# A change to a kernel

A Trainium2 kernel in raw Bass. Each change is traced through the code before it is run; then its result is given, and at the end why.

## The inputs

From the reference program:

~~~python
D_MODEL = 1024
BATCH = 1
SEQ = 1024
DEPTH = 1
MEM_LEN = 256
EXPAND = 2
D_MIX = EXPAND * D_MODEL
GLA_HEADS = 4
GLA_HEAD_K = 128
GLA_HEAD_V = 256
GLA_KEY_WIDTH = GLA_HEADS * GLA_HEAD_K
GLA_VAL_WIDTH = GLA_HEADS * GLA_HEAD_V
GLA_LOWRANK = 16
GLA_GATE_TAU = 16.0
HGRN_HEADS = 4
HGRN_HEAD_DIM = 128
HGRN_WIDTH = HGRN_HEADS * HGRN_HEAD_DIM
LB_FLOOR = 1e-30
XATTN_HEADS = 4
XATTN_HEAD_DIM = 128
XATTN_WIDTH = XATTN_HEADS * XATTN_HEAD_DIM
SPLIT_SIZES = (GLA_KEY_WIDTH, GLA_KEY_WIDTH, GLA_VAL_WIDTH, GLA_LOWRANK,
               HGRN_WIDTH, HGRN_WIDTH, HGRN_WIDTH,
               XATTN_WIDTH,
               D_MIX)
D_IN_PROJ = 6160
CHUNK = 16
NORM_EPS = 1e-6
PLE_DIM = 256
CHUNK_2 = 128
A_GROUPS = 8
A_GROUP_DIM = D_MODEL // A_GROUPS
A_WIDTH = A_GROUPS * A_GROUP_DIM
B_HEADS = 8
B_QK_DIM = 64
B_V_DIM = 2 * B_QK_DIM
B_QK_WIDTH = B_HEADS * 2 * B_QK_DIM
B_WIDTH = B_HEADS * B_V_DIM
Q_BLOCK = 128
ROPE_THETA = 10000.0
LN_EPS = 1e-5
RMS_EPS = 1e-5
def setup_inputs(seed=0):
    out = dict(first_inputs(seed))
    for name, value in second_inputs(seed + 1).items():
        if name != "x":
            out[name + "_2"] = value
    return out
def setup_inputs(seed=0):
    import zlib
    import numpy as np
    out = dict(_drawn_inputs(seed))
    spreads = {}
    factors = {'gla_b_gate': 3.449,
     'a_ln_g_2': 35.718,
     'a_ln_b_2': 64.0,
     'a_b_s_2': 8.0,
     'b_lam_q1_2': 3.693,
     'b_lam_k1_2': 8.0,
     'b_lam_q2_2': 64.0,
     'b_lam_k2_2': 64.0,
     'b_subln_g_2': 8.0}
    for name, (base, spread) in spreads.items():
        noise = np.random.default_rng([zlib.crc32(name.encode()), seed]).standard_normal(out[name].shape)
        drawn = base * np.exp(spread * noise) if base else spread * noise
        out[name] = __import__('jax').numpy.asarray(drawn.astype(out[name].dtype))
    for name, factor in factors.items():
        out[name] = (out[name] * factor).astype(out[name].dtype)
    return out
~~~

## The kernel

This version passes the check below. Parts that the changes do not touch are left out, as marked.

~~~python
from contextlib import ExitStack
import concourse.bass as bass
import concourse.mybir as mybir
import numpy as np
F32 = mybir.dt.float32
F32R = mybir.dt.float32r
I32 = mybir.dt.int32
ACT = mybir.ActivationFunctionType
ALU = mybir.AluOpType
AX = mybir.AxisListType
P = 128
TOK = 1024
D = 1024
KT = D // P
NT = TOK // P
HALF = 512
CB = 256
SLOTS = 4
# ... lines 19 to 24 left out
HEADS = 4
LEVELS = 7
CH = HALF // P
B_HEADS = 8
# ... lines 29 to 35 left out
Q1, K1, HQ, HF, XQ, GATE = 0, 512, 1024, 1536, 2048, 2560
ROWS1 = GATE + 2 * D
UA, ZA, ZB, GA, GB = 0, 1024, 2048, 3072, 4096
ROWS2 = GB + D
VA, QH, KH, VH, PG = 0, D, 2 * D, 3 * D, 4 * D
NORM, MEMN, GLAB, HLB, GLAN, HGN, XAN, SUBG, E1, E2, ROOT = 0, 8, 16, 20, 24, 26, 27, 28, 29, 30, 31
def build(nc, I, out):
    def dram(name, shape):
        return nc.dram_tensor(name, shape, F32, kind="Internal").ap()
    feat1 = dram("feat1", [ROWS1, TOK])
    tok1 = dram("tok1", [TOK, 1536])
# ... lines 47 to 50 left out
    feat2 = dram("feat2", [ROWS2, TOK])
    tok2 = dram("tok2", [TOK, 5 * D])
    ybT = dram("ybT", [D, TOK])
    prodA = dram("prodA", [D, TOK])
    prodB = dram("prodB", [D, TOK])
    ctx = ExitStack()
    with ctx:
# ... lines 58 to 61 left out
        ident = sb("ident", [P, P])
# ... lines 63 to 68 left out
        small = sb("small", [P, 64])
        at_hi = sb("at_hi", [P, KT, TOK], F32R)
        at_lo = sb("at_lo", [P, KT, TOK], F32R)
        w_raw = sb("w_raw", [P, 2, KT, CB])
        w_hi = [sb(f"w_hi{b}", [P, KT, CB], F32R) for b in range(2)]
        w_lo = [sb(f"w_lo{b}", [P, KT, CB], F32R) for b in range(2)]
# ... lines 75 to 111 left out
            X = sb("X", [P, NT, D], F32, own)
# ... lines 113 to 131 left out
        with ExitStack() as own:
            dq = sb("da_q", [P, NT, 2, 2, 32], F32, own)
            dk = sb("da_k", [P, NT, 2, 2, 32], F32, own)
            dtq = sb("da_tq", [P, 4, NT, 2, 32], F32, own)
            dtk = sb("da_tk", [P, 4, NT, 2, 32], F32, own)
            dqT = sb("da_qT", [P, TOK], F32, own)
            dkT = sb("da_kT", [P, TOK], F32, own)
            dv = sb("da_v", [P, NT, P], F32, own)
            dp = sb("da_p", [P, 2, TOK], F32, own)
            da = sb("da_a", [P, TOK], F32, own)
            daT = sb("da_aT", [P, NT, P], F32, own)
            dg = sb("da_gate", [P, TOK], F32, own)
            dy = sb("da_y", [P, TOK], F32, own)
            don = sb("da_on", [P, 2, P], F32, own)
            djunk = sb("da_junk", [P, P], F32, own)
# ... lines 147 to 156 left out
        ps_a = bank(2, 2)
        ps_b = bank(4, 2)
        ps_6, ps_7 = bank(6)[:, 0, :], bank(7)[:, 0, :]
# ... lines 160 to 165 left out
        def give_credits(eng, engine):
            for s, credit in credits.get(engine, []):
                eng.sem_inc(s, credit)
        w_loaded = [sem("w_loaded0"), sem("w_loaded1")]
        w_high = sem("w_high")
        w_split = credited("w_split", "pool", 2)
        tile_done = credited("tile_done", "pe", 8)
        tile_out = credited("tile_out", "act", 2)
        stored = [credited(f"stored{n}", "act", 16) for n in range(SLOTS)]
# ... lines 175 to 185 left out
        def phase_end(eng, n):
            eng.drain().then_inc(phase, 1)
            eng.wait_ge(phase, 5 * n)
        def root(pool, to, of, eps, sem_, between):
            shape = list(of.shape)
            pool.tensor_tensor(to, of, cols[:, eps:eps + 1].broadcast_to(shape), ALU.add).then_inc(sem_, 1)
            pool.wait_ge(sem_, between)
# ... lines 193 to 301 stand in the diff
                with act.Fori(0, s.n // 2) as it:
                    for b in range(2):
# ... lines 304 to 326 stand in the diff
        scaled, mem_tp, mem_ev, mem_prod, mem_out = (
            sem(n) for n in ("scaled", "mem_tp", "mem_ev", "mem_prod", "mem_out"))
        def p0_sp(sp):
            sp.dma_start(mem_in[:], I["mem"].rearrange("(t p) d -> p t d", p=P)).then_inc(mem_ld, 16)
            for to, of in ((ident, "ident"), (cols, "cols"), (causal, "causal"), (w_up, "w_up")):
                sp.dma_start(to[:], I[of]).then_inc(consts_in, 16)
            for n in range(2):
                sp.dma_start(w_mem[:, n, :, :].rearrange("p k n -> p (k n)"),
# ... lines 335 to 341 stand in the diff
                             I["w_mem"][(n + 2) * P:(n + 3) * P, :]).then_inc(memw_ld[n], 16)
        def p0_act(act):
            junk = stage[:].rearrange("p (a b) n -> p a (b n)", a=2)
            for t in range(MT + NT):
# ... lines 346 to 348 left out
                nc.scalar.activation(junk[:, t % 2], mem_in[:, t, :] if t < MT else x0[:, t - MT, :], ACT.Square,
                                     scale=D ** -0.5, accum_out=small[:, t:t + 1]).then_inc(ss_done, 1)
            act.wait_ge(consts_in, 64)
            for k in range(KT):
                act.wait_ge(mem_tp, k + 1)
                nc.scalar.activation(mem_t[:, k, :], ps_fill[k % 4][:, 0:MEM], ACT.Copy,
                                     scale=cols[:, MEMN + k:MEMN + k + 1]).then_inc(mem_ev, 1)
            for n in range(2 * KT):
                act.wait_ge(fill_tp, n + 1)
                nc.scalar.activation(at_hi[:, n % KT, n // KT * HALF:(n // KT + 1) * HALF], ps_fill[n % 4], ACT.Copy,
                                     scale=cols[:, NORM + n % KT:NORM + n % KT + 1]).then_inc(fill_hi, 1)
            for b in range(2):
                act.wait_ge(w_loaded[b], 16)
                nc.scalar.activation(w_hi[b][:], w_raw[:, b, :, :], ACT.Copy).then_inc(w_high, 1)
        def p0_dve(dve):
# ... lines 364 to 368 left out
            for n in range(8):
                dve.wait_ge(mem_prod, n + 1)
                if n < 4:
                    to, of = mkT[:, n, :], ps_6 if n % 2 == 0 else ps_7
                else:
                    blk, t = (n - 4) // 2, n % 2
                    to, of = mv[:, t, blk * CB:(blk + 1) * CB], ps_6 if n % 2 == 0 else ps_7
# ... lines 376 to 382 left out
        def p0_pe(pe):
# ... lines 384 to 393 left out
            for n in range(8):
                blk = n // 2
# ... lines 396 to 861 left out
        def fill_high(act, loads):
            for k in range(KT):
                act.wait_ge(fill_in[k % 2], 16 * ((loads + k) // 2 + 1))
                nc.scalar.activation(at_hi[:, k, :], fill[:, k % 2, :], ACT.Copy).then_inc(fill_hi, 1)
# ... lines 866 to 870 left out
        def p4_sp(sp):
            sp.dma_start(X[:], I["x"].rearrange("(t p) d -> p t d", p=P)).then_inc(x_in, 16)
# ... lines 873 to 875 left out
            all_products(sp, gemm_out[0])
            fill_load(sp, mixT[D:2 * D, :], FILLED1, KT)
            gemm_sp(sp, gemm_out[1])
            for t in range(NT):
                sp.wait_ge(n_scaled, t + 1)
                sp.dma_start(x2_dram[t * P:(t + 1) * P, :], X[:, t, :]).then_inc(x2_st, 16)
            sp.wait_ge(x2_st, 16 * NT)
        def p4_act(act):
            fill_high(act, 0)
            gemm_act(act, gemm_out[0])
# ... lines 886 to 892 stand in the diff
                nc.scalar.activation(xj[:], X[:, t, :], ACT.Square, scale=D ** -0.5,
                                     accum_out=small[:, t:t + 1]).then_inc(n_ss, 1)
            for n in range(2 * KT):
                act.wait_ge(fill_tp, 2 * KT + n + 1)
                nc.scalar.activation(at_hi[:, n % KT, n // KT * HALF:(n // KT + 1) * HALF], ps_fill[n % 4],
                                     ACT.Copy).then_inc(fill_hi, 1)
        def p4_dve(dve):
            fill_low(dve, FILLED0)
            dve.wait_ge(x_in, 16)
            gemm_dve_add(dve, gemm_out[0])
# ... lines 903 to 911 left out
            for n in range(2 * KT):
                k, h = n % KT, n // KT
                dve.wait_ge(fill_hi, FILLED2 + n + 1)
                part = slice(h * HALF, (h + 1) * HALF)
# ... lines 916 to 932 left out
        def p7_sp(sp):
# ... lines 934 to 938 left out
            with sp.Fori(0, NT) as it:
                row = sp.snap(it * P)
# ... lines 941 to 994 left out
        d_const, d_in, d_in_v = sem("d_const"), sem("d_in"), sem("d_in_v")
        d_tab, d_taba = sem("d_tab"), sem("d_taba")
        d_rq = sem("d_rq")
        d_rk = sem("d_rk")
        d_tq, d_tk = sem("d_tq"), sem("d_tk")
        d_eq = credited("d_eq", "act", 1)
        d_ek = credited("d_ek", "dve", 1)
# ... lines 1002 to 1004 left out
        d_e = credited("d_e", "act", 2)
        d_a = credited("d_a", "dve", 1)
        d_at = credited("d_at", "pe", 1)
        d_ate = credited("d_ate", "act", 1)
        d_o = credited("d_o", "pe", 1)
        d_ss, d_rs = sem("d_ss"), sem("d_rs")
        d_on = credited("d_on", "dve", 1)
        d_F = credited("d_F", "pe", 2)
        d_y = credited("d_y", "dve", 1)
        d_st = credited("d_st", "act", 16)
        DSCALE = DK ** -0.5
        AT_GROUPS = sum((qb + 4) // 4 for qb in range(NT))
        def p8_sp(sp):
# ... lines 1018 to 1034 stand in the diff
            for n, (a, b) in enumerate(((x1, c), (x2, s), (x2, c), (x1, s))):
                eng.tensor_tensor(tmp[:, n], a, b, ALU.mult).then_inc(done, 1)
            eng.wait_ge(done, it * 6 + 4)
            eng.tensor_tensor(x1, tmp[:, 0], tmp[:, 1], ALU.subtract).then_inc(done, 1)
# ... lines 1039 to 1050 stand in the diff
            turns = dang[:, 1]
            link(dve, nc.vector.tensor_tensor(dang[:, 0], dpos[:].rearrange("p (t o) -> p t o", o=1).broadcast_to([P, NT, 32]),
                                              dfr[:].broadcast_to([P, NT, 32]), ALU.mult))
            for n in range(2):
                shift = 0.25 if n == 0 else 0.0
                to = dcs[:, n, :, 0, :]
                link(dve, nc.vector.tensor_scalar(turns, dang[:, 0], 1 / (2 * np.pi), shift, ALU.mult, ALU.add))
                link(dve, nc.vector.tensor_scalar(turns, turns, ROUND, None, ALU.add))
                link(dve, nc.vector.tensor_scalar(turns, turns, ROUND, None, ALU.subtract))
                link(dve, nc.vector.scalar_tensor_tensor(to, turns, -TWO_PI_HI, dang[:, 0], ALU.mult, ALU.add))
# ... lines 1061 to 1066 left out
            nc.vector.tensor_reduce(dlam[:, 0:2], dlv[:, 0:4:2, :], AX.X, ALU.add).then_inc(d_tab, 1)
# ... lines 1068 to 1071 left out
            with dve.Fori(0, B_HEADS) as it:
                dve.wait_ge(d_in, it * 32 + 32)
                rope(dve, dq, dtq, d_rq, it)
                dve.wait_ge(d_tk, it + 1)
                nc.vector.tensor_copy(dkT[:], ps_b[:].rearrange("p a n -> p (a n)")).then_inc(d_ek, 1)
                scores_max(dve, it, 0)
                for qb in range(NT):
                    n = (qb + 1) * P
                    dve.wait_ge(d_e, it * 16 + (2 * qb + 4))
                    nc.vector.reciprocal(small[:, 8:10], small[:, 4:6]).then_inc(d_x, 1)
# ... lines 1082 to 1086 left out
                    dve.wait_ge(d_at, it * AT_GROUPS + (sum((q + 4) // 4 for q in range(qb)) + 1))
                    nc.vector.scalar_tensor_tensor(da[:, 0:n], dp[:, 0, 0:n], small[:, 8:9], dp[:, 1, 0:n], ALU.mult,
                                                   ALU.add).then_inc(d_a, 1)
                    if qb < NT - 1:
                        scores_max(dve, it, qb + 1)
                    dve.wait_ge(d_rs, it * 16 + (2 * qb + 2))
                    dve.wait_ge(d_F, it * 8 + (qb + 1))
                    nc.vector.tensor_scalar(don[:, qb % 2, :], ps_7[:, 0:P], small[:, 13:14], None, ALU.mult).then_inc(d_on, 1)
                    if qb == 0:
                        dve.wait_ge(d_in_v, it * 32 + 32)
                        dve.wait_ge(d_st, it * 16 + 16)
                    dve.wait_ge(d_F, it * 8 + (qb + 3))
                    tok = slice(qb * P, (qb + 1) * P)
                    nc.vector.scalar_tensor_tensor(dy[:, tok], ps_7[:, P:2 * P], dlam[:, 6:7], dg[:, tok], ALU.mult,
                                                   ALU.mult).then_inc(d_y, 1)
        def scores_max(dve, it, qb):
            for m, ps in enumerate((ps_a, ps_b)):
# ... lines 1104 to 1109 left out
                nc.vector.reduce_max(small[:, m:m + 1], flat[:, 0:(qb + 1) * P], AX.X).then_inc(d_x, 1)
                dve.wait_ge(d_x, x + 2)
                nc.vector.tensor_scalar(small[:, 2 + m:3 + m], small[:, m:m + 1], -DSCALE, None, ALU.mult).then_inc(d_nm, 1)
        def p8_act(act):
            act.wait_ge(d_tab, 1)
            for n in range(2):
# ... lines 1116 to 1144 stand in the diff
            for m, ps in enumerate((ps_a, ps_b)):
                act.wait_ge(d_nm, it * 16 + (2 * qb + m + 1))
                n = (qb + 1) * P
                nc.scalar.activation(dp[:, m, 0:n], ps[:].rearrange("p a n -> p (a n)")[:, 0:n], ACT.Exp,
# ... lines 1149 to 1188 stand in the diff
                pe.wait_ge(d_e, it * 16 + (2 * qb + m + 1))
                rows = slice(m * DK, (m + 1) * DK)
                for a in range(0, n, HALF):
                    w = min(HALF, n - a)
                    last = nc.tensor.matmul(ps[:, a // HALF, 0:w], dqT[rows, qb * P:(qb + 1) * P], dkT[rows, a:a + w],
                                            start=True, stop=True)
                last.then_inc(d_s, 1)
# ... lines 1196 to 1198 left out
        def p9_sp(sp):
# ... lines 1200 to 1209 left out
            sp.dma_start(X[:], x2_dram.rearrange("(t p) d -> p t d", p=P)).then_inc(x_in, 16)
# ... lines 1211 to 1238 left out
        def p9_act(act):
# ... lines 1240 to 1242 left out
            for k in range(KT):
                act.wait_ge(m_sum, 2 * k + 2)
                nc.scalar.activation(at_hi[:, k, :], fill[:, k % 2, :], ACT.Copy).then_inc(fill_hi, 1)
            gemm_act(act, gemm_last)
        def p9_dve(dve):
# ... lines 1248 to 1261 left out
            for t in range(NT):
                dve.wait_ge(p_prod, t + 1)
                dve.wait_ge(pg_in, 16 * (t + 1))
                link(dve, nc.vector.tensor_tensor(fill[:, t % 2, :], ps_a[:].rearrange("p a n -> p (a n)"),
                                                  fill[:, t % 2, :], ALU.mult))
                nc.vector.scalar_tensor_tensor(X[:, t, :], X[:, t, :], ALPHA, fill[:, t % 2, :], ALU.mult,
                                               ALU.add).then_inc(p_out, 1)
# ... lines 1269 to 1275 stand in the diff
                    last = nc.vector.bn_stats(st[:, 6 * n:6 * n + 6], X[:, t, n * HALF:(n + 1) * HALF])
                link(dve, last)
                nc.vector.bn_aggr(small[:, 0:2], st).then_inc(n_var, 1)
                dve.wait_ge(n_root, 2 * t + 2)
                link(dve, nc.vector.tensor_scalar(X[:, t, :], X[:, t, :], small[:, 0:1], small[:, 2:3], ALU.subtract, ALU.mult))
                link(dve, nc.vector.tensor_tensor(X[:, t, :], X[:, t, :], bc[:, 0, :], ALU.mult))
                nc.vector.tensor_tensor(X[:, t, :], X[:, t, :], bc[:, 1, :], ALU.add).then_inc(n_out, 1)
        block = ctx.enter_context(nc.Block())
        @block.sync
        def _(sp):
# ... lines 1286 to 1294 left out
            p4_sp(sp)
            phase_end(sp, 5)
# ... lines 1297 to 1306 stand in the diff
        def _(pool):
            give_credits(pool, "pool")
            p0_pool(pool)
            phase_end(pool, 1)
            low_of(pool, gemm1)
# ... lines 1312 to 1316 left out
            low_of(pool, gemm_out[0] + gemm_out[1])
            for t in range(NT):
                pool.wait_ge(n_ss, t + 1)
                root(pool, small[:, 16 + t:17 + t], small[:, t:t + 1], E1, n_rs, 2 * t + 1)
# ... lines 1321 to 1330 stand in the diff
            for t in range(NT):
                pool.wait_ge(n_var, t + 1)
                root(pool, small[:, 2:3], small[:, 1:2], E2, n_root, 2 * t + 1)
        @block.scalar
        def _(act):
# ... lines 1336 to 1343 left out
            phase_end(act, 4)
            p4_act(act)
# ... lines 1346 to 1356 stand in the diff
        def _(dve):
            give_credits(dve, "dve")
# ... lines 1359 to 1364 left out
            p3_dve(dve)
            phase_end(dve, 4)
# ... lines 1367 to 1375 stand in the diff
        def _(pe):
            give_credits(pe, "pe")
# ... lines 1378 to 1384 left out
            phase_end(pe, 4)
            p4_pe(pe)
# ... lines 1387 to 1395 stand in the diff
    k, n = w.shape
    kt = k // P
    return np.ascontiguousarray(w.reshape(kt, P, n // width, width).transpose(2, 1, 0, 3)).reshape(n // width * P, kt * width)
def columns(v):
    return v.reshape(-1, P).T
def level_masks():
    j, i = np.arange(P)[:, None], np.arange(P)[None, :]
    masks = [(j // (2 * s) == i // (2 * s)) & (j % (2 * s) < s) & (i % (2 * s) >= s) for s in (P >> (n + 1) for n in range(LEVELS))]
    return np.stack(masks + [i == j], 1).astype(np.float32).reshape(P, -1)
def kernel(**inputs):
    import concourse.bacc as bacc
    from concourse.bass_utils import run_bass_kernel_spmd
# ... lines 1408 to 1422 stand in the diff
        "final_norm": a["final_norm_w"],
        "pT": a["p_2"][0, 0].T, "w_ple": a["w_ple_2"][0],
        "positions": a["positions_2"][0].reshape(NT, P).T,
# ... lines 1426 to 1428 left out
        "lam": np.concatenate([a[f"b_lam_{n}_2"][0] for n in ("q1", "k1", "q2", "k2")]),
        "ln_g": a["ln_g_2"][0], "ln_b": a["ln_b_2"][0],
        "ident": np.eye(P, dtype=np.float32),
# ... lines 1432 to 1438 left out
    feed, I = {}, {}
# ... lines 1440 to 1442 left out
        I[name] = nc.dram_tensor(f"in_{name}", v.shape, mybir.dt.from_np(v.dtype), kind="ExternalInput").ap()
# ... lines 1444 to 1447 left out
~~~

## The check

Each version is built for the chip and then run in the instruction-level simulator with its race detector on. The run must end, and the outputs must be finite and agree with the reference within bounds. A version can fail by a data race, a semaphore race, a deadlock, NaN or inf, wrong values, a read of memory that it has not written, or a refusal by the build. The simulator fills memory that was never written with NaN and refuses most reads of bytes that still belong to an earlier tile.

## Change 1, to the kernel above

~~~diff
--- before.py
+++ after.py
@@ -193,109 +193,112 @@
             pool.tensor_tensor(to, to, cols[:, ROOT:ROOT + 1].broadcast_to(shape), ALU.pow).then_inc(sem_, 1)
         class Segment:
             g, u = 0, 0
-            def __init__(self, w, blk, n, form, func, dest, at, scale=1.0):
-                self.w, self.blk, self.n, self.form, self.func = w, blk, n, form, func
-                self.dest, self.at, self.scale = dest, at, scale
-                self.g0, self.u0 = Segment.g, Segment.u
+            def __init__(self, n, form, func, dest, at, scale=1.0):
+                self.n, self.form, self.func, self.dest, self.at, self.scale = n, form, func, dest, at, scale
+                self.place(Segment.g, Segment.u, 2, 0)
                 Segment.g += n
                 Segment.u += n if func is not None else 0
+                self.u_end = Segment.u
+            def place(self, g, u, stride, it0):
+                self.first, self.stride = g, stride
+                self.g0, self.u0, self.at0 = g - it0 * stride, u - it0 * stride, self.at - it0 * 2 * CB
+        def alternate(segs, it0):
+            g, u = segs[0].first, segs[0].u0
+            for n, s in enumerate(segs):
+                s.place(g + 2 * n, u + 2 * n, 2 * len(segs), it0)
+            return segs
         Segment.g = Segment.u = 0
         gemm1 = [
-            Segment(I["w1"], 0, 2, "F", ACT.Copy, feat1, Q1, P ** -0.5),
-            Segment(I["w1"], 2, 2, "F", ACT.Copy, feat1, K1),
-            Segment(I["w1"], 8, 4, "F", ACT.Copy, feat1, HQ),
-            Segment(I["w1"], 4, 4, "T", ACT.Copy, tok1, 0),
-            Segment(I["w1"], 12, 2, "T", ACT.Copy, tok1, D),
-            Segment(I["w1"], 14, 2, "F", ACT.Copy, feat1, XQ),
-            Segment(I["w1"], 16, 8, "F", ACT.Silu, feat1, GATE),
+            Segment(2, "F", ACT.Copy, feat1, Q1, P ** -0.5),
+            Segment(2, "F", ACT.Copy, feat1, K1),
+            Segment(4, "F", ACT.Copy, feat1, HQ),
+            Segment(4, "T", ACT.Copy, tok1, 0),
+            Segment(2, "T", ACT.Copy, tok1, D),
+            Segment(2, "F", ACT.Copy, feat1, XQ),
+            Segment(8, "F", ACT.Silu, feat1, GATE),
         ]
-        gemm_out = [[Segment(I["w_out1"], 4 * h, 4, "T", None, None, 0)] for h in range(2)]
+        gemm_out = [[Segment(4, "T", None, None, 0)] for h in range(2)]
         gemm2 = [
-            Segment(I["w2"], 12, 12, "T", ACT.Copy, tok2, QH),
-            Segment(I["w2"], 4, 4, "T", ACT.Gelu, tok2, VA),
-            Segment(I["w2"], 0, 4, "F", ACT.Gelu, feat2, UA),
-            Segment(I["w2"], 8, 4, "F", ACT.Silu, feat2, ZA),
-            Segment(I["w2"], 24, 4, "F", ACT.Silu, feat2, ZB),
-            Segment(I["w2"], 28, 8, "F", ACT.Sigmoid, feat2, GA),
-            Segment(I["w_pg"], 0, 4, "T", ACT.Sigmoid, tok2, PG),
+            Segment(12, "T", ACT.Copy, tok2, QH),
+            Segment(4, "F", ACT.Silu, feat2, ZB),
         ]
-        gemm_a = [Segment(I["w_ba"], 0, 4, "F", ACT.Copy, prodA, 0)]
-        gemm_b = [Segment(I["w_bb"], 0, 4, "F", ACT.Copy, prodB, 0)]
-        gemm_last = [Segment(I["w_out2"], 0, 2, "T", None, None, 0),
-                     Segment(I["w_out2"], 2, 2, "T", None, None, 2 * CB)]
-        every = gemm1 + gemm_out[0] + gemm_out[1] + gemm2 + gemm_a + gemm_b + gemm_last
-        def load_blocks(sp, s, first, last):
-            if first == last:
-                return
-            with sp.Fori(first, last) as it:
-                for b in range(2):
-                    row = sp.snap((it * 2 + (s.blk + b)) * P)
-                    sp.wait_ge(w_split, it * 2 + (s.g0 + b + 1))
-                    sp.dma_start(w_raw[:, b, :, :].rearrange("p k n -> p (k n)"),
-                                 s.w[bass.ds(row, P), :]).then_inc(w_loaded[b], 16)
+        beside_attention = (
+            (0, 2, alternate([Segment(4, "T", ACT.Gelu, tok2, VA), Segment(4, "F", ACT.Gelu, feat2, UA)], 0)),
+            (2, 4, alternate([Segment(4, "F", ACT.Silu, feat2, ZA), Segment(4, "T", ACT.Sigmoid, tok2, PG)], 2)),
+            (4, 8, alternate([Segment(8, "F", ACT.Sigmoid, feat2, GA)], 4)),
+        )
+        gemm_a = [Segment(4, "F", ACT.Copy, prodA, 0)]
+        gemm_b = [Segment(4, "F", ACT.Copy, prodB, 0)]
+        gemm_last = [Segment(2, "T", None, None, c) for c in (0, 2 * CB)]
+        BLOCKS = Segment.g
+        def load_pair(sp, pair):
+            for b in range(2):
+                row = sp.snap(pair * (2 * P) + b * P)
+                sp.wait_ge(w_split, pair * 2 + (b + 1))
+                sp.dma_start(w_raw[:, b, :, :].rearrange("p k n -> p (k n)"),
+                             I["weights"][bass.ds(row, P), :]).then_inc(w_loaded[b], 16)
         def gemm_sp(sp, segs):
-            load_blocks(sp, segs[0], 1, segs[0].n // 2)
-            for s in segs[1:]:
-                load_blocks(sp, s, 0, s.n // 2)
-            after = every.index(segs[-1]) + 1
-            if after < len(every):
-                load_blocks(sp, every[after], 0, 1)
+            with sp.Fori(segs[0].first // 2 + 1, min((segs[-1].first + segs[-1].n) // 2 + 1, BLOCKS // 2)) as pair:
+                load_pair(sp, pair)
         def split_low(pool, it, b):
             pool.wait_ge(w_high, it * 2 + (b + 1))
             pool.tensor_tensor(w_lo[b][:], w_raw[:, b, :, :], w_hi[b][:].bitcast(F32),
                                ALU.subtract).then_inc(w_split, 1)
         def low_of(pool, segs):
-            first = segs[0].g0 // 2 + 1
-            last = min((segs[-1].g0 + segs[-1].n) // 2 + 1, Segment.g // 2)
-            with pool.Fori(first, last) as it:
+            with pool.Fori(segs[0].first // 2 + 1, min((segs[-1].first + segs[-1].n) // 2 + 1, BLOCKS // 2)) as it:
                 for b in range(2):
                     split_low(pool, it, b)
-        def split_high(act, it, b, g):
-            act.wait_ge(w_loaded[b], it * 16 + (g // 2 + 1) * 16)
+        def split_high(act, s, it, b):
+            act.wait_ge(tile_done, it * (4 * s.stride) + (4 * (s.g0 + b) + 12))
+            act.wait_ge(w_loaded[b], it * (8 * s.stride) + (s.g0 // 2 + 2) * 16)
             nc.scalar.activation(w_hi[b][:], w_raw[:, b, :, :], ACT.Copy).then_inc(w_high, 1)
-        def gemm_tile(pe, s, it, b, i):
-            if i == 0:
-                pe.wait_ge(w_split, it * 2 + (s.g0 + b + 3))
-            pe.wait_ge(tile_out, it * 8 + (4 * (s.g0 + b) + i + 1))
+        PARTS = 4
+        def gemm_part(pe, s, it, b, i, part):
+            if part == 0:
+                if i == 0:
+                    pe.wait_ge(w_split, it * s.stride + (s.g0 + b + 3))
+                pe.wait_ge(tile_out, it * (4 * s.stride) + (4 * (s.g0 + b) + i + 1))
             if s.form == "F":
                 f, h = i // 2, i % 2
-                for k in range(KT):
+                for k in range(part * KT // PARTS, (part + 1) * KT // PARTS):
                     wh, wl = [x[b][:, k, f * P:(f + 1) * P] for x in (w_hi, w_lo)]
                     ah, al = [x[:, k, h * HALF:(h + 1) * HALF] for x in (at_hi, at_lo)]
                     nc.tensor.matmul(ps_gemm[i % 2], wh, ah, start=(k == 0), stop=False)
                     nc.tensor.matmul(ps_gemm[i % 2], wh, al, start=False, stop=False)
                     last = nc.tensor.matmul(ps_gemm[i % 2], wl, ah, start=False, stop=(k == KT - 1))
             else:
-                for j in range(2):
+                for n in range(part * 2 * KT // PARTS, (part + 1) * 2 * KT // PARTS):
+                    j, k = n // KT, n % KT
                     t = 2 * i + j
                     o = ps_gemm[i % 2][:, j * CB:(j + 1) * CB]
-                    for k in range(KT):
-                        wh, wl = [x[b][:, k, :] for x in (w_hi, w_lo)]
-                        ah, al = [x[:, k, t * P:(t + 1) * P] for x in (at_hi, at_lo)]
-                        nc.tensor.matmul(o, ah, wh, start=(k == 0), stop=False)
-                        nc.tensor.matmul(o, ah, wl, start=False, stop=False)
-                        last = nc.tensor.matmul(o, al, wh, start=False, stop=(k == KT - 1))
-            last.then_inc(tile_done, 1)
+                    wh, wl = [x[b][:, k, :] for x in (w_hi, w_lo)]
+                    ah, al = [x[:, k, t * P:(t + 1) * P] for x in (at_hi, at_lo)]
+                    nc.tensor.matmul(o, ah, wh, start=(k == 0), stop=False)
+                    nc.tensor.matmul(o, ah, wl, start=False, stop=False)
+                    last = nc.tensor.matmul(o, al, wh, start=False, stop=(k == KT - 1))
+            if part == PARTS - 1:
+                last.then_inc(tile_done, 1)
         def gemm_pe(pe, segs):
             for s in segs:
                 with pe.Fori(0, s.n // 2) as it:
                     for b in range(2):
                         for i in range(4):
-                            gemm_tile(pe, s, it, b, i)
+                            for part in range(PARTS):
+                                gemm_part(pe, s, it, b, i, part)
         def evacuate(act, s, it, b, i):
             t = 4 * (s.g0 + b) + i
-            act.wait_ge(tile_done, it * 8 + (t + 9))
-            act.wait_ge(stored[i], it * 32 + (s.u0 + b + 1) * 16)
+            act.wait_ge(tile_done, it * (4 * s.stride) + (t + 9))
+            act.wait_ge(stored[i], it * (16 * s.stride) + (s.u0 + b + 1) * 16)
             nc.scalar.activation(stage[:, i, :], ps_gemm[i % 2], s.func, scale=s.scale).then_inc(tile_out, 1)
             if s.form == "F":
-                row = it * (2 * CB) + (s.at + b * CB + (i // 2) * P)
+                row = it * (2 * CB) + (s.at0 + b * CB + (i // 2) * P)
                 to = s.dest[bass.ds(row, P), (i % 2) * HALF:(i % 2 + 1) * HALF]
                 of = stage[:, i, :]
             else:
-                col = it * (2 * CB) + (s.at + b * CB)
+                col = it * (2 * CB) + (s.at0 + b * CB)
                 to = s.dest[2 * i * P:2 * (i + 1) * P, bass.ds(col, CB)].rearrange("(t p) n -> p t n", p=P)
                 of = stage[:, i, :].rearrange("p (t n) -> p t n", t=2)
-            act.wait_ge(tile_out, it * 8 + (t + 3))
+            act.wait_ge(tile_out, it * (4 * s.stride) + (t + 3))
             act.dma_start(to, of).then_inc(stored[i], 16)
         def gemm_act(act, segs):
             for s in segs:
@@ -304,23 +307,30 @@
                         if s.func is not None:
                             for i in range(4):
                                 evacuate(act, s, it, b, i)
-                        if s is not every[-1]:
-                            act.wait_ge(tile_done, it * 8 + (4 * (s.g0 + b) + 12))
-                            split_high(act, it, b, s.g0 + 2)
+                        if s is not gemm_last[-1]:
+                            split_high(act, s, it, b)
+        def beside_part(pe, segs, it, n):
+            pair, b, i, part = n // (8 * PARTS), n // (4 * PARTS) % 2, n // PARTS % 4, n % PARTS
+            gemm_part(pe, segs[pair], it, b, i, part)
+        def beside_out(act, segs, it, n):
+            pair, b, i = n // 8, n // 4 % 2, n % 4
+            evacuate(act, segs[pair], it, b, i)
+            if i == 3:
+                split_high(act, segs[pair], it, b)
         def gemm_dve_add(dve, segs):
             for s in segs:
                 with dve.Fori(0, s.n // 2) as it:
                     for b in range(2):
                         for i in range(4):
                             dve.wait_ge(tile_done, it * 8 + (4 * (s.g0 + b) + i + 9))
-                            x = X[:, 2 * i:2 * i + 2, bass.ds(it * (2 * CB) + (s.at + b * CB), CB)]
+                            x = X[:, 2 * i:2 * i + 2, bass.ds(it * (2 * CB) + (s.at0 + b * CB), CB)]
                             nc.vector.tensor_tensor(x, ps_gemm[i % 2].rearrange("p (t n) -> p t n", t=2), x,
                                                     ALU.add).then_inc(tile_out, 1)
         def all_stored(eng, segs):
             for n in range(SLOTS):
-                eng.wait_ge(stored[n], 16 * (segs[-1].u0 + segs[-1].n + 1))
+                eng.wait_ge(stored[n], 16 * (segs[-1].u_end + 1))
         def all_products(eng, segs):
-            eng.wait_ge(tile_done, 4 * (segs[-1].g0 + segs[-1].n) + 8)
+            eng.wait_ge(tile_done, 4 * (segs[-1].first + segs[-1].n) + 8)
         consts_in, mem_ld, ss_done, rs_done = (sem(n) for n in ("consts_in", "mem_ld", "ss_done", "rs_done"))
         x_ld = [sem(f"x_ld{t}") for t in range(NT)]
         memw_ld = [sem("memw_ld0"), sem("memw_ld1")]
@@ -335,7 +345,8 @@
                              I["w_mem"][n * P:(n + 1) * P, :]).then_inc(memw_ld[n], 16)
             for t in range(NT):
                 sp.dma_start(x0[:, t, :], I["x"][t * P:(t + 1) * P, :]).then_inc(x_ld[t], 16)
-            load_blocks(sp, every[0], 0, 1)
+            with sp.Fori(0, 1) as pair:
+                load_pair(sp, pair)
             for n in range(2):
                 sp.wait_ge(mem_prod, 2 * n + 2)
                 sp.dma_start(w_mem[:, n, :, :].rearrange("p k n -> p (k n)"),
@@ -886,7 +897,7 @@
             all_products(act, gemm_out[0])
             fill_high(act, KT)
             gemm_act(act, gemm_out[1])
-            act.wait_ge(tile_out, 4 * (gemm_out[1][0].g0 + 4) + 2)
+            act.wait_ge(tile_out, 4 * (gemm_out[1][0].first + 4) + 2)
             for t in range(NT):
                 if t:
                     act.wait_ge(n_ss, t)
@@ -1018,17 +1029,17 @@
             for to, of in ((dposi[:], I["positions"]), (dfr[:, 0, :], I["freq"].partition_broadcast(P)),
                            (dlv[:].rearrange("p a n -> p (a n)"), I["lam"].partition_broadcast(P))):
                 sp.dma_start(to, of).then_inc(d_const, 16)
-            with sp.Fori(0, B_HEADS) as it:
-                row = sp.snap(it * P)
-                sp.wait_ge(d_ek, it + 1)
-                sp.wait_ge(d_eq, it + 1)
-                for to, at in ((dq, QH), (dk, KH)):
-                    sp.dma_start(to[:].rearrange("p t m a n -> p t (m a n)"),
-                                 tok2[:, at:at + D].rearrange("(t p) n -> p t n", p=P)[:, :, bass.ds(row, P)]).then_inc(d_in, 16)
-                sp.wait_ge(d_o, it * 8 + 1)
-                sp.dma_start(dv[:], tok2[:, VH:VH + D].rearrange("(t p) n -> p t n", p=P)[:, :, bass.ds(row, P)]).then_inc(d_in_v, 16)
-                sp.wait_ge(d_y, it * 8 + 1)
-                sp.dma_start(dg[:], feat2[ZB:ZB + D, :][bass.ds(row, P), :]).then_inc(d_in_v, 16)
+            for h0, h1, segs in beside_attention:
+                with sp.Fori(h0, h1) as it:
+                    row = sp.snap(it * P)
+                    sp.wait_ge(d_ek, it + 1)
+                    sp.wait_ge(d_eq, it + 1)
+                    for to, at in ((dq, QH), (dk, KH)):
+                        sp.dma_start(to[:].rearrange("p t m a n -> p t (m a n)"),
+                                     tok2[:, at:at + D].rearrange("(t p) n -> p t n", p=P)[:, :, bass.ds(row, P)]
+                                     ).then_inc(d_in, 16)
+                    for n in range(len(segs)):
+                        load_pair(sp, it * len(segs) + (segs[0].g0 // 2 + n + 1))
         def rope(eng, x, tmp, done, it):
             x1, x2 = x[:, :, :, 0, :], x[:, :, :, 1, :]
             c, s = [dcs[:, n].broadcast_to([P, NT, 2, 32]) for n in range(2)]
@@ -1039,12 +1050,17 @@
             eng.tensor_tensor(x2, tmp[:, 2], tmp[:, 3], ALU.add).then_inc(done, 1)
         def p8_pool(pool):
             pool.wait_ge(d_taba, 3)
-            with pool.Fori(0, B_HEADS) as it:
-                pool.wait_ge(d_in, it * 32 + 32)
-                rope(pool, dk, dtk, d_rk, it)
-                for qb in range(NT):
-                    pool.wait_ge(d_ss, it * 8 + (qb + 1))
-                    root(pool, small[:, 13:14], small[:, 12:13], E2, d_rs, it * 16 + (2 * qb + 1))
+            for h0, h1, segs in beside_attention:
+                every = NT // (2 * len(segs))
+                with pool.Fori(h0, h1) as it:
+                    pool.wait_ge(d_in, it * 32 + 32)
+                    rope(pool, dk, dtk, d_rk, it)
+                    for qb in range(NT):
+                        pool.wait_ge(d_ss, it * 8 + (qb + 1))
+                        root(pool, small[:, 13:14], small[:, 12:13], E2, d_rs, it * 16 + (2 * qb + 1))
+                        if qb % every == every - 1:
+                            n = qb // every
+                            split_low(pool, it * len(segs) + (segs[0].g0 // 2 + n // 2 + 1), n % 2)
         def p8_dve(dve):
             dve.wait_ge(d_const, 48)
             link(dve, nc.vector.tensor_copy(dpos[:], dposi[:]))
@@ -1116,29 +1132,40 @@
                 nc.scalar.activation(dcs[:, n], dcs[:, n], ACT.Sin).then_inc(d_taba, 1)
             act.wait_ge(d_tab, 2)
             nc.scalar.activation(dlam[:, 2:4], dlam[:, 0:2], ACT.Exp).then_inc(d_taba, 1)
-            with act.Fori(0, B_HEADS) as it:
-                act.wait_ge(d_tq, it + 1)
-                nc.scalar.activation(dqT[:], ps_a[:].rearrange("p a n -> p (a n)"), ACT.Copy).then_inc(d_eq, 1)
-                g = 0
-                for qb in range(NT):
-                    n = (qb + 1) * P
-                    if qb == 0:
-                        attention_exp(act, it, qb)
-                    for j in range((qb + 4) // 4):
-                        w = min(4, qb + 1 - 4 * j)
-                        act.wait_ge(d_at, it * AT_GROUPS + (g + 2))
-                        if j == 0:
-                            act.wait_ge(d_o, it * 8 + (qb + 1))
-                        nc.scalar.activation(daT[:, 4 * j:4 * j + w, :].rearrange("p a n -> p (a n)"), ps_6[:, 0:w * P],
-                                             ACT.Copy).then_inc(d_ate, 1)
-                        g += 1
-                    if qb < NT - 1:
-                        attention_exp(act, it, qb + 1)
-                    act.wait_ge(d_o, it * 8 + (qb + 2))
-                    nc.scalar.activation(djunk[:], ps_7[:, 0:P], ACT.Square, scale=P ** -0.5,
-                                         accum_out=small[:, 12:13]).then_inc(d_ss, 1)
-                act.wait_ge(d_y, it * 8 + 9)
-                act.dma_start(ybT[bass.ds(it * P, P), :], dy[:]).then_inc(d_st, 16)
+            for h0, h1, segs in beside_attention:
+                with act.Fori(h0, h1) as it:
+                    per = len(segs)
+                    row = act.snap(it * P)
+                    act.wait_ge(d_o, it * 8 + 1)
+                    act.dma_start(dv[:], tok2[:, VH:VH + D].rearrange("(t p) n -> p t n", p=P)[:, :, bass.ds(row, P)]
+                                  ).then_inc(d_in_v, 16)
+                    act.wait_ge(d_y, it * 8 + 1)
+                    act.dma_start(dg[:], feat2[ZB:ZB + D, :][bass.ds(row, P), :]).then_inc(d_in_v, 16)
+                    act.wait_ge(d_tq, it + 1)
+                    nc.scalar.activation(dqT[:], ps_a[:].rearrange("p a n -> p (a n)"), ACT.Copy).then_inc(d_eq, 1)
+                    g = 0
+                    for qb in range(NT):
+                        n = (qb + 1) * P
+                        if qb == 0:
+                            attention_exp(act, it, qb)
+                        for j in range((qb + 4) // 4):
+                            w = min(4, qb + 1 - 4 * j)
+                            act.wait_ge(d_at, it * AT_GROUPS + (g + 2))
+                            if j == 0:
+                                act.wait_ge(d_o, it * 8 + (qb + 1))
+                            nc.scalar.activation(daT[:, 4 * j:4 * j + w, :].rearrange("p a n -> p (a n)"), ps_6[:, 0:w * P],
+                                                 ACT.Copy).then_inc(d_ate, 1)
+                            g += 1
+                        if qb < NT - 1:
+                            attention_exp(act, it, qb + 1)
+                        for n in range(per - 1):
+                            beside_out(act, segs, it, per * qb + n)
+                        act.wait_ge(d_o, it * 8 + (qb + 2))
+                        nc.scalar.activation(djunk[:], ps_7[:, 0:P], ACT.Square, scale=P ** -0.5,
+                                             accum_out=small[:, 12:13]).then_inc(d_ss, 1)
+                        beside_out(act, segs, it, per * qb + per - 1)
+                    act.wait_ge(d_y, it * 8 + 9)
+                    act.dma_start(ybT[bass.ds(it * P, P), :], dy[:]).then_inc(d_st, 16)
             act.wait_ge(d_st, 16 * (B_HEADS + 1))
         def attention_exp(act, it, qb):
             act.wait_ge(d_a, it * 8 + (qb + 1))
@@ -1149,40 +1176,48 @@
                                      bias=small[:, 2 + m:3 + m], scale=DSCALE,
                                      accum_out=small[:, 4 + m:5 + m]).then_inc(d_e, 1)
         def p8_pe(pe):
-            with pe.Fori(0, B_HEADS) as it:
-                pe.wait_ge(d_e, it * 16 + 2)
-                for x, ps, done, ready in ((dq, ps_a, d_tq, d_rq), (dk, ps_b, d_tk, d_rk)):
-                    pe.wait_ge(ready, it * 6 + 6)
-                    for t in range(NT):
-                        last = nc.tensor.transpose(ps[:, t // 4, (t % 4) * P:(t % 4 + 1) * P],
-                                                   x[:, t].rearrange("p m a n -> p (m a n)"), ident[:])
-                    last.then_inc(done, 1)
-                pe.wait_ge(d_eq, it + 2)
-                pe.wait_ge(d_ek, it + 2)
-                attention_scores(pe, it, 0)
-                g = 0
-                for qb in range(NT):
-                    if qb < NT - 1:
-                        attention_scores(pe, it, qb + 1)
-                    pe.wait_ge(d_a, it * 8 + (qb + 2))
-                    for j in range((qb + 4) // 4):
-                        w = min(4, qb + 1 - 4 * j)
+            for h0, h1, segs in beside_attention:
+                with pe.Fori(h0, h1) as it:
+                    pe.wait_ge(d_e, it * 16 + 2)
+                    for x, ps, done, ready in ((dq, ps_a, d_tq, d_rq), (dk, ps_b, d_tk, d_rk)):
+                        pe.wait_ge(ready, it * 6 + 6)
+                        for t in range(NT):
+                            last = nc.tensor.transpose(ps[:, t // 4, (t % 4) * P:(t % 4 + 1) * P],
+                                                       x[:, t].rearrange("p m a n -> p (m a n)"), ident[:])
+                        last.then_inc(done, 1)
+                    pe.wait_ge(d_eq, it + 2)
+                    pe.wait_ge(d_ek, it + 2)
+                    attention_scores(pe, it, 0)
+                    per = len(segs) * PARTS
+                    g = 0
+                    for qb in range(NT):
+                        if qb < NT - 1:
+                            attention_scores(pe, it, qb + 1)
+                        for n in range(per // 2):
+                            beside_part(pe, segs, it, qb * per + n)
+                        pe.wait_ge(d_a, it * 8 + (qb + 2))
+                        for j in range((qb + 4) // 4):
+                            w = min(4, qb + 1 - 4 * j)
+                            pe.wait_ge(d_ate, it * AT_GROUPS + (g + 1))
+                            for b in range(w):
+                                kb = 4 * j + b
+                                last = nc.tensor.transpose(ps_6[:, b * P:(b + 1) * P], da[:, kb * P:(kb + 1) * P], ident[:])
+                            last.then_inc(d_at, 1)
+                            g += 1
+                        for n in range(per // 2, per * 3 // 4):
+                            beside_part(pe, segs, it, qb * per + n)
                         pe.wait_ge(d_ate, it * AT_GROUPS + (g + 1))
-                        for b in range(w):
-                            kb = 4 * j + b
-                            last = nc.tensor.transpose(ps_6[:, b * P:(b + 1) * P], da[:, kb * P:(kb + 1) * P], ident[:])
-                        last.then_inc(d_at, 1)
-                        g += 1
-                    pe.wait_ge(d_ate, it * AT_GROUPS + (g + 1))
-                    if qb == 0:
-                        pe.wait_ge(d_in_v, it * 32 + 32)
-                    pe.wait_ge(d_on, it * 8 + (qb + 1))
-                    pe.wait_ge(d_y, it * 8 + (qb + 1))
-                    for kb in range(qb + 1):
-                        last = nc.tensor.matmul(ps_7[:, 0:P], daT[:, kb, :], dv[:, kb, :], start=(kb == 0), stop=(kb == qb))
-                    last.then_inc(d_o, 1)
-                    pe.wait_ge(d_on, it * 8 + (qb + 2))
-                    nc.tensor.transpose(ps_7[:, P:2 * P], don[:, qb % 2, :], ident[:]).then_inc(d_F, 1)
+                        if qb == 0:
+                            pe.wait_ge(d_in_v, it * 32 + 32)
+                        pe.wait_ge(d_on, it * 8 + (qb + 1))
+                        pe.wait_ge(d_y, it * 8 + (qb + 1))
+                        for kb in range(qb + 1):
+                            last = nc.tensor.matmul(ps_7[:, 0:P], daT[:, kb, :], dv[:, kb, :], start=(kb == 0), stop=(kb == qb))
+                        last.then_inc(d_o, 1)
+                        for n in range(per * 3 // 4, per):
+                            beside_part(pe, segs, it, qb * per + n)
+                        pe.wait_ge(d_on, it * 8 + (qb + 2))
+                        nc.tensor.transpose(ps_7[:, P:2 * P], don[:, qb % 2, :], ident[:]).then_inc(d_F, 1)
         def attention_scores(pe, it, qb):
             n = (qb + 1) * P
             for m, ps in enumerate((ps_a, ps_b)):
@@ -1269,7 +1304,7 @@
             dve.wait_ge(p_out, NT)
             gemm_dve_add(dve, gemm_last)
             dve.wait_ge(bc_in, 48)
-            dve.wait_ge(tile_out, 4 * Segment.g + 2)
+            dve.wait_ge(tile_out, 4 * BLOCKS + 2)
             for t in range(NT):
                 st = small[:, 16:28]
                 for n in range(2):
@@ -1297,10 +1332,11 @@
             gemm_sp(sp, gemm2)
             all_stored(sp, gemm2)
             phase_end(sp, 6)
+            p8_sp(sp)
+            all_stored(sp, beside_attention[-1][2])
+            phase_end(sp, 7)
             p7_sp(sp)
             gemm_sp(sp, gemm_a)
-            phase_end(sp, 7)
-            p8_sp(sp)
             phase_end(sp, 8)
             p9_sp(sp)
         @block.gpsimd
@@ -1321,10 +1357,10 @@
             phase_end(pool, 5)
             low_of(pool, gemm2)
             phase_end(pool, 6)
+            p8_pool(pool)
+            phase_end(pool, 7)
             p7_pool(pool)
             low_of(pool, gemm_a)
-            phase_end(pool, 7)
-            p8_pool(pool)
             phase_end(pool, 8)
             low_of(pool, gemm_b)
             low_of(pool, gemm_last)
@@ -1346,11 +1382,11 @@
             phase_end(act, 5)
             gemm_act(act, gemm2)
             phase_end(act, 6)
+            p8_act(act)
+            phase_end(act, 7)
             p7_act(act)
             gemm_act(act, gemm_a)
             all_stored(act, gemm_a)
-            phase_end(act, 7)
-            p8_act(act)
             phase_end(act, 8)
             p9_act(act)
         @block.vector
@@ -1367,9 +1403,9 @@
             p4_dve(dve)
             phase_end(dve, 5)
             phase_end(dve, 6)
+            p8_dve(dve)
+            phase_end(dve, 7)
             p7_dve(dve)
-            phase_end(dve, 7)
-            p8_dve(dve)
             phase_end(dve, 8)
             p9_dve(dve)
         @block.tensor
@@ -1387,9 +1423,9 @@
             phase_end(pe, 5)
             p5_pe(pe)
             phase_end(pe, 6)
+            p8_pe(pe)
+            phase_end(pe, 7)
             p7_pe(pe)
-            phase_end(pe, 7)
-            p8_pe(pe)
             phase_end(pe, 8)
             p9_pe(pe)
 def blocks(w, width=CB):
@@ -1408,15 +1444,21 @@
     a = {k: np.asarray(v) for k, v in inputs.items()}
     w1, w2 = a["w_in"][0], a["w_in_2"][0]
     glr = slice(2048, 2064)
-    w1_wide = np.concatenate([w1[:, :2048], w1[:, 2064:]], 1)
+    main = np.concatenate([w1[:, :2048], w1[:, 2064:]], 1)
+    gate_p = a["w_ple_gate_2"][0]
+    weights = np.concatenate([blocks(w) for w in (
+        main[:, 0:1024], main[:, 2048:3072], main[:, 1024:2048], main[:, 3072:],
+        a["w_out"][0][:D], a["w_out"][0][D:],
+        w2[:, 3072:7168],
+        w2[:, 1024:1536], w2[:, 0:512], w2[:, 1536:2048], w2[:, 512:1024],
+        w2[:, 2048:2560], gate_p[:, :512], w2[:, 2560:3072], gate_p[:, 512:],
+        w2[:, 7168:],
+        a["w_branch_a_2"][0], a["w_branch_b_2"][0], a["w_out_2"][0])], 0)
     arrays = {
         "x": a["x"][0], "mem": a["mem"][0],
-        "w1": blocks(w1_wide), "w_glr": blocks(w1[:, 2048:2048 + P], P),
+        "weights": weights, "w_glr": blocks(w1[:, 2048:2048 + P], P),
         "w_up": a["gla_w_gate_up"][0],
         "w_mem": blocks(a["w_mem_kv"][0]),
-        "w_out1": np.concatenate([blocks(a["w_out"][0][h * D:(h + 1) * D]) for h in range(2)], 0),
-        "w2": blocks(w2), "w_pg": blocks(a["w_ple_gate_2"][0]),
-        "w_ba": blocks(a["w_branch_a_2"][0]), "w_bb": blocks(a["w_branch_b_2"][0]), "w_out2": blocks(a["w_out_2"][0]),
         "cols": np.concatenate([columns(v) for v in (
             a["norm_w"][0], a["mem_norm_w"][0], a["gla_b_gate"][0], a["hgrn_lower_bounds"][0], a["gla_norm_w"][0],
             a["hgrn_norm_w"][0], a["xattn_norm_w"][0], a["b_subln_g_2"][0], np.repeat(np.float32([EPS1, EPS2, -0.5]), P))], 1),
~~~

### Trace

1. Hunks in order.
- Segment: drops the weight array and block index; adds `place`, `first`, `stride`, `at0` and `alternate`.
- gemm2 shrinks to QH/KH/VH and ZB. VA, UA, ZA, PG and GA/GB move to `beside_attention`.
- `load_pair`, `gemm_sp`, `low_of`: one array `I["weights"]`; semaphores w_split, w_loaded, w_high.
- `split_high`, `gemm_part` in four parts, `evacuate`: thresholds scale with stride; ps_gemm, stage, tile_done, tile_out, stored.
- `beside_part`, `beside_out`; `all_stored` uses u_end; `all_products` uses first.
- p0_sp and p4_act: first load and threshold rewritten.
- p8 on SP, Pool, ACT, PE: three head loops with interleaved product work; dv/dg loads move to ACT.
- p9: BLOCKS. Phase lists: p8 precedes p7.
- Host: weight concatenation.

2. Numbering. gemm1 has 2+2+4+4+2+2+8 = 24 blocks, gemm_out 8 (to 32), gemm2 16 (to 48), beside 8+8+8 (to 72), gemm_a 76, gemm_b 80, gemm_last 84. BLOCKS = 84. The u counts are 24, 40, 64, 68 and 72, since gemm_out has func None.

3. Does `alternate` place things correctly?
- Group 0: VA g0 = 48, UA 50, stride 4. Head 1 gives 52 and 54.
- Group 1 starts at 56 with it0 = 2: ZA g0 = 56-8 = 48, PG 50; at it=2 these are 56 and 58. ZA at0 = 2048-1024 = 1024, and 1024+2*512 = 2048. PG at0 = 3072; it=2 gives 4096 = PG, and it=3 with b=1 ends at 3072+1536+256+256 = 5120, the edge of tok2.
- Group 2 starts at 64 with stride 2: g0 = 56, so it=4 gives 64. at0 = 3072-2048 = 1024; it=7 ends at row 1024+3584+512 = 5120 = ROWS2.

The u0 values shift the same way (40, 42; 40, 42; 48). The placement holds.

4. Host order against those numbers. Old blk 4 is column 1024, and `w2[:, 1024:1536], w2[:, 0:512], w2[:, 1536:2048], w2[:, 512:1024]` gives VA, UA, VA, UA. Then come ZA 2048, gate, ZA 2560, gate, then 7168 onward for eight blocks. gemm2 needs old 12..23 and 24..27, which is 3072:7168. gemm1 needs old blocks 0-3, 8-11, 4-7, 12-23, which is the listed order. All pieces are 1024 rows deep, so every block row is 2048 wide, matching w_raw's KT*CB.

5. Which pairs does SP load? p0: pair 0. gemm1: 1..12. gemm_out: 13,14 and 15,16. gemm2: 17..24. p8: it=0 gives `0*2 + (24+n+1)` = 25, 26; it=1 27, 28; it=2 29, 30; it=3 31, 32; it=4 33; it=7 36. gemm_a: 37, 38. gemm_b: 39, 40. gemm_last: 41. There is no gap or repeat. Each waits for `w_split, pair * 2 + (b + 1)`; with credit 2 that means blocks through 2*pair+b-2 are split, so w_raw[b] is free.

6. High and low splits. Block g ends at tile_done 8+4(g+1) = 4g+12, the value in `split_high`. The load of block g+2 is (g/2+2)*16, matching `it * (8 * s.stride) + (s.g0 // 2 + 2) * 16`. Pool in head 0 has every=2 and splits blocks 50, 51, 52, 53 at qb = 1, 3, 5, 7. ACT performs their high splits at the ends of blocks 48..51, tile index n = 3, 7, 11, 15, which are the same qb values. In head 4 every=4: blocks 66 and 67 at qb 3 and 7, the same on both sides. Head 7 leaves 72 and 73 split, which gemm_a expects.

7. Tile counts. With two segments PE issues 64 parts, or 16 tiles, per head, and ACT calls beside_out at `per * qb + n`, 16 times. With one segment it is 32 parts and 8 tiles. PE's tile T waits for tile_out T+1, meaning tile T-2 is evacuated. ACT's store waits for tile_out T+3, its own increment after credit 2. stage slot i waits for stored (u+1)*16, the prior store of that slot.

8. Can the four engines deadlock? Follow head 0, qb=1.
- PE: scores(2), tile 2 in full, d_a(1), transposes, half of tile 3, d_ate, PV giving d_o, the rest of tile 3, then d_on.
- ACT: copies daT, exp(2), evacuates tile 2 (complete before PE's d_a wait), waits d_o, Square giving d_ss, then evacuates tile 3 and splits block 50 high, needing tile_done 3 and pair 25.
- Tile 3 needs tile 1 evacuated, which ACT did at the end of qb=0, before its qb=1 copies. Its remaining parts follow d_o without needing d_on.
- Pool does the root first and only then waits for w_high, so DVE and d_F are not held by it.
- Pair 25 needs blocks through 48 and 49 split; gemm2's low_of range 17..24 did those.

Pair 26 b=0 needs block 50 (qb=1), and block 52's high split needs it only at qb=5. SP reaches head 1's dq/dk loads after block 51's split at qb=3; head 1 needs them later. At head 1, pair 27 needs blocks 52 and 53, split in head 0. At head 4, pair 33 needs 64 and 65, split in head 3. The first block of each head after head 0 was split by the preceding qb=7. No cycle appears.

9. Are split accumulation groups safe? Form F part p covers k = 2p, 2p+1, with start only at k=0. Form T parts 0,1 cover j=0 and parts 2,3 j=1, so the j=1 start clears bank bits only after j=0 is complete. The Trainium skill's PSUM page says first_mm clears a whole bank's bits over the written quadrants. Intervening matmuls go to ps_a, ps_b, ps_6 and ps_7, banks 2..7. ps_gemm's definition is left out; its two-tile rotation and the printed map leave banks 0 and 1. `last` is set in the final part, and PE completes in order.

10. dv and dg on the ACT queue. dv waits `d_o, it * 8 + 1`, the prior head's last PV; dg waits `d_y, it * 8 + 1`, its last read. Both hold credits 1, so head 0 starts. Consumers wait for the full `it * 32 + 32`, covering both DMAs, so a mixed partial count cannot pass. ACT issues these before waiting for d_tq, so no cycle forms.

11. Do gemm writes collide with attention reads? During p8 reads are tok2 columns 1024..4095 and feat2 rows 3072 minus D... more exactly ZB. Correction: ZA is 1024, ZB 2048, GA 3072, GB 4096, by the unpack line. Step 3 used ZA = 2048, so redo it: ZA at0 = 1024-1024 = 0, giving 1024 at it=2 and ending at 2048. GA's arithmetic (3072) stands. ZB rows 2048..3071 are read; writes cover 0..2047 and 3072..5119. tok2 writes cover 0..1023 and 4096..5119. All disjoint, and QH/KH/VH/ZB landed under `all_stored(sp, gemm2)` at 16*41.

12. Phase swap. p7 replaces its operands only after phase 7. By then ACT has waited for every beside tile's tile_done, and SP has waited for stored 16*65. All five engines run p8, phase 7, p7, phase 8. prodA's stores are awaited before phase 8 and ybT's by d_st. Between phases 5 and 6 the printed lists preload nothing for p7. p7's body, stage's allocation and other possible users of the name `every` are left out.

13. Added neighbours. Pool's split_low uses only SBUF operands, legal there. The ACT product evacuation reads PSUM and writes stage. Loop bounds such as `Fori(4, 8)` resemble the earlier nonzero start of 1. The w_lo[b] overwrite follows w_high, which follows tile_done of its last reader. Old w_hi was read by Pool before w_split allowed that tile.

14. Weighing. No failing line was found. The riskiest new access is ACT overwriting w_hi[b] amid attention while PE and Pool use it; `act.wait_ge(tile_done, it * (4 * s.stride) + (4 * (s.g0 + b) + 12))` closes it, together with PE's w_split wait. Remaining risk lies in left-out definitions and build resources. The forecast is a pass.

Verdict before the run: it passes the check (chance of passing: 88 in 100).

### Result

The version passed the check.

## Why change 1 passed

A near version deadlocked:

~~~text
DeadlockException: Deadlock detected!
simulate(): machine quiescent with 7 timeline(s) still parked — deadlock:
  The program has branches, so an instruction said to be still to come may never run.
  Core 0: PL is stuck at I-1749 (TensorTensor, kernel.py:245): w_high (Sem102) is 82 and must be >= 83. Everything found on this core that adds to it has run; ACT I-4894 (Activation, kernel.py:254) is the last in program order.
  Core 0: SP is stuck at I-804 (DMACopy, kernel.py:1258): n_out (Sem193) is 0 and must be >= 1. DVE I-6679 (TensorTensor, kernel.py:1317) would add 1, but comes 31 instructions after I-14735, where DVE is stuck; 7 more instructions would add to it.
[cut]
~~~

From that version to this one:

~~~diff
--- before.py
+++ after.py
@@ -230,5 +230,5 @@
         gemm_a = [Segment(4, "F", ACT.Copy, prodA, 0)]
         gemm_b = [Segment(4, "F", ACT.Copy, prodB, 0)]
-        gemm_last = [Segment(4, "T", None, None, 0)]
+        gemm_last = [Segment(2, "T", None, None, c) for c in (0, 2 * CB)]
         BLOCKS = Segment.g
         def load_pair(sp, pair):
@@ -308,5 +308,5 @@
                             for i in range(4):
                                 evacuate(act, s, it, b, i)
-                        if s not in gemm_last:
+                        if s is not gemm_last[-1]:
                             split_high(act, s, it, b)
         def beside_part(pe, segs, it, n):
~~~

The weight pipeline could most easily have broken at its tail. `split_high` for block g+2 runs when block g ends. p0 splits blocks 0 and 1, so the products of blocks 0 to 81 must issue splits 2 to 83, and only blocks 82 and 83 may skip theirs. `BLOCKS` is 84.

Two lines keep this right: `gemm_last = [Segment(2, "T", None, None, c) for c in (0, 2 * CB)]` cuts the tail into blocks 80, 81 and 82, 83, and `if s is not gemm_last[-1]` exempts only the second segment. `w_high` therefore reaches 84.

The near version has one segment of 4 and `if s not in gemm_last`. All four tail blocks skip the split, so the last split is of block 81 and `w_high` stays at 82. `low_of` still runs pair 41, where `split_low` waits for 41 * 2 + 1 = 83. The message says exactly this: PL stuck, `w_high` is 82 and must be >= 83, with ACT I-4894 as the last adder in program order. PE would then lack the `w_split` for block 82, and SP's wait on `n_out` is likely a consequence. The rule comes from the code's counts, and the message confirms it.

On a chip. No chip run of this version is shown, and a pass in the simulator leaves that open.

The trace in hindsight. The forecast was right. Steps 6 to 8 decided it: the split counts inside attention and the order of waits recount correctly. Step 3 is false in "ZA at0 = 2048-1024 = 1024, and 1024+2*512 = 2048": ZA is 1024, so at0 is 0 and it=2 gives 1024; step 11 corrects it. Step 5 counted the loads to pair 41, but no step counted the high splits to 84 or opened the `gemm_last[-1]` exemption, the place where the near version hung. Step 14 named another access as riskiest. Step 9 rested on a guess that ps_gemm holds banks 0 and 1; step 12 named p7's body, stage and `every` as left out. The pass settles those doubts for the simulator only.

To carry over. When a change regroups the segments of a pipeline that prepares block g+2 while finishing block g, count preparations against consumer waits through the very last blocks, and check that the end exemption covers exactly the final two.
